# A change to a kernel

A Trainium2 kernel in raw Bass. Each change is traced through the code before it is run; then its result is given, and at the end why.

## The inputs

From the reference program:

~~~python
D_MODEL = 1024
BATCH = 1
SEQ = 512
DEPTH = 1
N_BRANCH = 3
MIX_W = D_MODEL // 2
RWKV_HEAD = 64
RWKV_HEADS = MIX_W // RWKV_HEAD
RWKV_DECAY_RANK = 64
RWKV_A_RANK = 64
RWKV_G_RANK = 128
RWKV_GN_EPS = RWKV_HEAD * 1e-5
S5_GROUP = 16
S5_GROUPS = MIX_W // S5_GROUP
S5_STATE = 64
GLA_HEADS = 4
GLA_DV = MIX_W // GLA_HEADS
GLA_DK = GLA_DV // 2
GLA_GATE_RANK = 16
GLA_GATE_NORM = 16.0
GLA_CHUNK = 64
N_MEM = 256
XA_HEADS = 4
XA_HEAD = D_MODEL // XA_HEADS
D_FF = 2816
CONV_W = 3
NORM_EPS = 1e-6
RWKV_SIZES = (MIX_W, MIX_W, MIX_W, RWKV_DECAY_RANK, RWKV_A_RANK, RWKV_G_RANK)
RWKV_COLS = 3 * MIX_W + RWKV_DECAY_RANK + RWKV_A_RANK + RWKV_G_RANK
S5_COLS = MIX_W
GLA_SIZES = (GLA_HEADS * GLA_DK, GLA_HEADS * GLA_DK, MIX_W, GLA_GATE_RANK, MIX_W)
GLA_COLS = 2 * GLA_HEADS * GLA_DK + 2 * MIX_W + GLA_GATE_RANK
GATE_COLS = N_BRANCH * D_MODEL
IN_SIZES = (RWKV_COLS, S5_COLS, GLA_COLS, GATE_COLS)
N_IN = RWKV_COLS + S5_COLS + GLA_COLS + GATE_COLS
DEPTH_2 = 2
def setup_inputs(seed=0):
    out = dict(first_inputs(seed))
    for name, value in second_inputs(seed + 1).items():
        if name != "x":
            out[name + "_2"] = value
    return out
def setup_inputs(seed=0):
    import zlib
    import numpy as np
    out = dict(_drawn_inputs(seed))
    spreads = {}
    factors = {'rw_w_up': 3.807,
     'rw_a0': 4.933,
     'rw_k_k': 8.0,
     'rw_k_a': 8.0,
     'rw_ln_w': 8.0,
     'rw_ln_b': 8.0,
     's5_a_re': 64.0,
     's5_a_im': 40.856,
     's5_b_re': 58.808,
     's5_b_im': 57.624,
     's5_c_re': 58.96,
     's5_c_im': 57.256,
     's5_log_step': 42.312,
     's5_b_glu': 8.0,
     'gla_norm': 8.0,
     'norm_mem': 8.0,
     'norm_xattn': 8.0,
     'norm_ffn': 3.951,
     'ffn_conv_b': 3.916,
     'ctx_2': 4.053,
     'norm_mix_w_2': 3.673,
     'attn_q_norm_2': 8.0,
     'attn_k_norm_2': 8.0,
     'hgrn_out_norm_2': 6.91,
     'norm_ffn_w_2': 3.218}
    for name, (base, spread) in spreads.items():
        noise = np.random.default_rng([zlib.crc32(name.encode()), seed]).standard_normal(out[name].shape)
        drawn = base * np.exp(spread * noise) if base else spread * noise
        out[name] = __import__('jax').numpy.asarray(drawn.astype(out[name].dtype))
    for name, factor in factors.items():
        out[name] = (out[name] * factor).astype(out[name].dtype)
    return out
~~~

## The kernel

This version passes the check below. Parts that the changes do not touch are left out, as marked.

~~~python
import itertools
import math
from contextlib import ExitStack, contextmanager
import numpy as np
import concourse.bass as bass
from concourse import mybir
from concourse.alu_op_type import AluOpType as ALU
F32 = mybir.dt.float32
F32R = mybir.dt.float32r
ACT = mybir.ActivationFunctionType
AX = mybir.AxisListType
P = 128
# ... lines 13 to 32 left out
ADA_TILES = 2 * 6 * DT
ADA_WIDE = 512
ADA_QUADS = ADA_TILES * P // (4 * ADA_WIDE)
ADA_GROUPS = ADA_QUADS * DT
VECS = [("norm_mix", 8), ("mu", 16), ("w0", 4), ("a0", 4), ("k_k", 4), ("k_a", 4), ("r_k", 4),
        ("ln_w", 4), ("ln_b", 4), ("s5_are", 16), ("s5_aim", 16), ("s5_step", 16), ("s5_d", 4),
        ("b_glu", 4), ("gk_b", 2), ("gla_norm", 1), ("norm_mem", 8), ("norm_xattn", 8),
        ("norm_ffn", 8), ("conv0", FT * 2), ("conv1", FT * 2), ("conv2", FT * 2), ("conv_b", FT * 2),
        ("norm_final", 8), ("c", 16), ("ada_b", 96), ("nmix2", 16), ("nffn2", 16), ("q_norm", 1),
        ("k_norm", 1), ("lb0", 8), ("lb1", 8), ("out_norm", 8), ("final2", 8)]
VCOL, NV = {}, 0
for _n, _w in VECS:
    VCOL[_n] = NV
    NV += _w
CONSTS = [("ident", 128), ("ones", 128), ("pair", 128), ("swap", 128), ("le", 64), ("lt", 64),
          ("lt16", 64), ("gt16", 64), ("gt32", 64), ("gt64", 64), ("id64", 64), ("reset", 768)]
CCOL, NC_ = {}, 0
for _n, _w in CONSTS:
    CCOL[_n] = NC_
    NC_ += _w
RW_SLOTS = (12, 13, 14, 4, 5, 6, 7, 0, 1, 2, 3, 8, 9, 10, 11)
SECTIONS = [("w_rw", 5, 3 * DT * P), ("gates0", 2, 4096), ("branch0", 1, 4096),
            ("w_s5", 1, 4096), ("glu", 1, 2048), ("gates1", 2, 4096), ("branch1", 1, 4096),
            ("w_gla", 3, 4096), ("gates2", 2, 4096), ("branch2", 1, 4096),
            ("w_out", 2, 4096), ("wk", 2, 4096), ("wv", 2, 4096), ("wq", 2, 4096), ("wo", 2, 4096), ("ffn_up", 11, 4096),
            ("ffn_down", 8, FT * P), ("q2", 2, 4096), ("k2", 1, 2048), ("v2", 1, 2048), ("wo2", 2, 4096),
            ("ffn_up2a", 4, 4096), ("ffn_down2a", 8, 8 * P), ("ffn_up2b", 4, 4096), ("ffn_down2b", 8, 8 * P),
            ("ffn_up2c", 3, 4096), ("ffn_down2c", 8, 6 * P), ("hgrn", 2 * DT, 3 * DT * P), ("wo3", 2, 4096),
            ("ffn_up3", 11, 4096), ("ffn_down3", 8, FT * P)]
class Count:
    def __init__(self, sem):
        self.sem, self.base = sem, 0
    def at(self, k, i=None, per=0):
        return self.base + k if i is None else i * per + (self.base + k)
def counted_turn(k, pe):
    pe.sem_inc(k.count("turns_taken").sem, 1)
class Steps:
    def __init__(self, eng, count):
        self.eng, self.sem, self.n, self.i, self.per = eng, count.sem, count.base, None, 0
    def tick(self):
        self.n += 1
        return 1
    def now(self):
        return self.n if self.i is None else self.i * self.per + self.n
    @contextmanager
    def loop(self, n, per):
        start = self.n
        with self.eng.Fori(0, n) as i:
            self.i, self.per = i, per
            yield i
        assert self.n - start == per, (self.n - start, per)
        self.i, self.n = None, start + n * per
class Kernel:
    def __init__(self, nc, dram, out, upto):
        self.nc, self.dram, self.out, self.upto = nc, dram, out, upto
        self.ctx = ExitStack()
        self.counts, self.made = {}, {}
        self.place = {}
        g = 0
        self.stream = []
        for name, n, size in SECTIONS:
            self.place[name] = g
            self.stream += [(name, i, size) for i in range(n)]
            g += n
        self.used = 0
        self.tiles = 0
    def sb(self, name, shape, ctx=None, dtype=F32):
        self.made[name] = self.made.get(name, 0) + 1
        if self.made[name] > 1:
            name += f"_{self.made[name]}"
        return (ctx or self.ctx).enter_context(self.nc.sbuf_tensor(name, shape, dtype))
    def count(self, name):
        if name not in self.counts:
            self.counts[name] = Count(self.ctx.enter_context(self.nc.semaphore(name)))
        return self.counts[name]
    def vec(self, name, t=0, w=1):
        return self.V[:, VCOL[name] + t:VCOL[name] + t + w]
    def const(self, name, a=0, w=None):
        w = dict(CONSTS)[name] if w is None else w
        return self.K[:, CCOL[name] + a:CCOL[name] + a + w]
# ... lines 113 to 119 stand in the diff
    def engine(self, eng, name, ends):
        return Steps(eng, self.count(name))
    def load_slot(self, sp, g):
        name, i, size = self.stream[g]
        sp.dma_start(self.ring[:, g % 2, 0:size], self.dram[name][i]).then_inc(self.slot_loaded[g % 2].sem, 16)
def program(nc, dram, out, park, upto=99):
    k = Kernel(nc, dram, out, upto)
    k.park = park
    with k.ctx:
        build(k)
def build(k):
    nc = k.nc
    k.V = k.sb("vectors", [P, NV])
    k.K = k.sb("constants", [P, NC_])
    k.X = k.sb("residual", [P, DT, T])
    k.ring = k.sb("ring", [P, 2, SLOT])
    k.MOD = k.sb("modulation", [P, ADA_TILES, 2])
    k.root_gain = k.sb("root_of_squared_gain", [P, DT])
    k.BANKS = k.ctx.enter_context(nc.psum_tensor("banks", [P, 8, 512], F32))
    k.PS = [k.BANKS[:, b, :] for b in range(8)]
    k.eps = {x: k.sb(f"eps{n}", [P, 1]) for n, x in enumerate((NORM_EPS, GN_EPS, 1e-12, 1e-5, 1.0, 0.25))}
    k.slot_loaded = [k.count("slot_loaded_even"), k.count("slot_loaded_odd")]
    k.tile_ready = k.count("tile_ready")
    k.emptied = {"vector": k.count("emptied_by_vector"), "scalar": k.count("emptied_by_scalar")}
    for c in k.emptied.values():
        c.base = 8
    k.dve_steps = k.count("vector_steps")
    k.act_steps = k.count("scalar_steps")
    k.pe_steps = k.count("tensor_steps")
    k.pool_steps = k.count("gpsimd_steps")
    inputs_loaded = k.count("inputs_loaded")
    k.arena1 = ExitStack()
    with k.arena1:
        first_block(k, inputs_loaded)
    if k.upto >= 20:
        k.arena2 = ExitStack()
        with k.arena2:
            second_block(k)
    store(k)
def store(k):
    stored, summed = k.count("output_stored"), k.count("squares_summed")
    rooted, made = k.count("result_rooted"), k.count("result_normed")
    with ExitStack() as s:
        RS = k.sb("result_root", [P, L], s)
        with k.stage() as (block, ends):
            @block.scalar
            def _(a):
                e = k.engine(a, "scalar_steps", ends)
                a.wait_ge(summed.sem, summed.base)
                inverse_root(e, RS[:], k.PS[4], 1.0 / D, k.eps[NORM_EPS])
                a.sem_inc(rooted.sem, 1)
                ends["scalar_steps"] = 2
            @block.vector
            def _(v):
                e = k.engine(v, "vector_steps", ends)
                v.wait_ge(rooted.sem, rooted.at(1))
                for t in range(DT):
                    x = k.X[:, t, LAT]
                    v.scalar_tensor_tensor(x, x, k.vec("final2", t), RS[:], ALU.mult, ALU.mult).then_inc(made.sem, 1)
            @block.sync
            def _(sp):
                for t in range(0, DT, 2):
                    sp.wait_ge(made.sem, made.at(t + 2))
                    sp.dma_start(k.out[:, t:t + 2], k.X[:, t:t + 2, LAT]).then_inc(stored.sem, 16)
                sp.wait_ge(stored.sem, 16 * (DT // 2))
class Split:
    def __init__(self, k, name, width, ctx, first=0, tiles=DT):
        self.first = first
        self.hi = k.sb(name + "_high", [P, tiles, width], ctx, F32R)
        self.lo = k.sb(name + "_low", [P, tiles, width], ctx, F32R)
    def at(self, t, cols, rows=slice(0, P)):
        c = slice(cols.start - self.first, cols.stop - self.first)
        return self.hi[rows, t, c], self.lo[rows, t, c]
    def operand(self, cols):
        return lambda kk: self.at(kk, cols)
def low_part(e, out, x, hi):
    e.eng.tensor_tensor(out, x, hi.bitcast(F32), ALU.subtract).then_inc(e.sem, e.tick())
class Place:
    def __init__(self, lay, s, i, n):
        self.lay, self.s, self.i, self.n = lay, s, i, n
# ... lines 200 to 208 left out
        before = sum(1 for x in lay.owner[:n % lay.per_slot + 1] if x == name) + (n // lay.per_slot) * len(mine)
# ... lines 210 to 262 left out
        self.part, self.scale, self.wait = part, scale, wait
# ... lines 264 to 656 left out
        ends.update(squared=DT, squares_added=1, squares_summed=1, prepared=1)
# ... lines 658 to 705 left out
def at(buf, t, a=None, b=None):
    a = 0 if a is None else a
    b = buf.shape[2] if b is None else b
    if isinstance(t, int):
        return buf[:, t, a:b]
    return buf[:, bass.ds(t, 1), a:b].rearrange("p a n -> p (a n)")
# ... lines 712 to 1223 left out
        S = k.sb("s5_gate", [P, MT, L], s)
# ... lines 1225 to 1235 left out
def s5_states(k, U, Y, s):
# ... lines 1237 to 1243 left out
    ANG = k.sb("s5_angles", [P, 2, 2, L], s)
# ... lines 1245 to 1275 left out
    first_turned, first_reduced = k.count("s5_first_turns_ready"), k.count("s5_first_angles_ready")
    def by_tensor(pe, n):
        pass
    def by_gpsimd(g):
        for i in range(2):
            g.wait_ge(first_turned.sem, first_turned.at(i + 1))
            g.tensor_tensor(ANG[:, i], ANG[:, i], RND[:, i], ALU.subtract).then_inc(first_reduced.sem, 1)
    def by_scalar(e, n):
# ... lines 1284 to 1299 left out
        if n == 3:
            a.wait_ge(first_reduced.sem, first_reduced.at(1))
# ... lines 1302 to 1308 left out
            v.wait_ge(done.sem, done.at(1))
            t(w["mag"], w["t0"], re, ALU.mult).then_inc(e.sem, e.tick())
            v.wait_ge(e.sem, e.now())
            t(w["tau"], w["t0"], im, ALU.mult).then_inc(e.sem, e.tick())
            v.wait_ge(e.sem, e.now())
            v.tensor_scalar(w["tau"], w["tau"], 1.0 / (2 * math.pi), None, ALU.mult).then_inc(e.sem, e.tick())
            v.wait_ge(e.sem, e.now())
            v.tensor_scalar(w["t1"], w["tau"], RMID, RMID, ALU.add, ALU.subtract).then_inc(e.sem, e.tick())
            v.wait_ge(e.sem, e.now())
            t(w["tau"], w["tau"], w["t1"], ALU.subtract).then_inc(e.sem, e.tick())
            v.wait_ge(e.sem, e.now())
            v.sem_inc(ready.sem, 1)
            v.wait_ge(done.sem, done.at(2))
            t(w["sn"], w["sn"], w["mag"], ALU.mult).then_inc(e.sem, e.tick())
            v.wait_ge(e.sem, e.now())
            t(w["sh"], w["sh"], w["sh"], ALU.mult).then_inc(e.sem, e.tick())
            v.wait_ge(e.sem, e.now())
            t(w["sh"], w["sh"], w["mag"], ALU.mult).then_inc(e.sem, e.tick())
            v.wait_ge(e.sem, e.now())
            v.tensor_scalar(w["t0"], w["mag"], -1.0, None, ALU.add).then_inc(e.sem, e.tick())
            v.wait_ge(e.sem, e.now())
            v.scalar_tensor_tensor(w["t0"], w["sh"], -2.0, w["t0"], ALU.mult, ALU.add).then_inc(e.sem, e.tick())
            v.wait_ge(e.sem, e.now())
            t(w["den"], re, re, ALU.mult).then_inc(e.sem, e.tick())
            v.wait_ge(e.sem, e.now())
            t(w["t1"], im, im, ALU.mult).then_inc(e.sem, e.tick())
            v.wait_ge(e.sem, e.now())
            t(w["den"], w["den"], w["t1"], ALU.add).then_inc(e.sem, e.tick())
            v.wait_ge(e.sem, e.now())
            v.reciprocal(w["den"], w["den"]).then_inc(e.sem, e.tick())
            v.wait_ge(e.sem, e.now())
            for out, x, y, op in (("fre", re, im, ALU.add), ("fim", im, re, ALU.subtract)):
                t(w["t1"], w["t0"] if op == ALU.add else w["sn"], re, ALU.mult).then_inc(e.sem, e.tick())
                v.wait_ge(e.sem, e.now())
                t(w[out], w["sn"] if op == ALU.add else w["t0"], im, ALU.mult).then_inc(e.sem, e.tick())
                v.wait_ge(e.sem, e.now())
                t(w[out], w["t1"], w[out], op).then_inc(e.sem, e.tick())
                v.wait_ge(e.sem, e.now())
                t(w[out], w[out], w["den"], ALU.mult).then_inc(e.sem, e.tick())
                v.wait_ge(e.sem, e.now())
            v.memset(UP[:], RMID).then_inc(e.sem, e.tick())
            v.memset(DOWN[:], -RMID).then_inc(e.sem, e.tick())
            v.wait_ge(e.sem, e.now())
            v.sem_inc(ready.sem, 1)
        if n == 1:
            re, im, fre, fim = SC[:, 0], SC[:, 1], *(W[x][:].rearrange("p (t a) -> p t a", a=1).to_broadcast([P, ST, 32])
                                                     for x in ("fre", "fim"))
            part = TMP[:].rearrange("p a (t n) -> p a t n", n=32)
            v.wait_ge(fetched.sem, fetched.at(48))
            t(SCN[:, 0], im, fim, ALU.mult).then_inc(e.sem, e.tick())
            t(SCN[:, 1], re, fim, ALU.mult).then_inc(e.sem, e.tick())
            t(part[:, 0], re, fre, ALU.mult).then_inc(e.sem, e.tick())
            t(part[:, 1], im, fre, ALU.mult).then_inc(e.sem, e.tick())
            v.wait_ge(e.sem, e.now())
            t(SC[:, 0], part[:, 0], SCN[:, 0], ALU.subtract).then_inc(e.sem, e.tick())
            t(SCN[:, 0], SCN[:, 0], part[:, 0], ALU.subtract).then_inc(e.sem, e.tick())
            v.scalar_tensor_tensor(SCN[:, 1], SCN[:, 1], -1.0, part[:, 1], ALU.mult, ALU.subtract).then_inc(e.sem, e.tick())
            v.wait_ge(e.sem, e.now())
    linear(k, "w_s5", [k.H.operand(LAT)], keep, on="scalar", fetch=fetch,
           aside=dict(scalar=by_scalar, vector=by_vector, tensor=by_tensor, gpsimd=by_gpsimd),
           more=dict(small_weights_loaded=48, s5_steps_by_scalar=2, s5_steps_by_vector=2, s5_first_turns_ready=2,
                     s5_first_angles_ready=2))
    with k.stage() as (block, ends):
        @block.gpsimd
        def _(g):
            e = k.engine(g, "gpsimd_steps", ends)
            for i in range(2, ST):
                a = ANG[:, i % 2]
                g.wait_ge(turns.sem, turns.at(i - 1))
                g.wait_ge(turned.sem, turned.at(i - 1))
                g.tensor_tensor(a, a, RND[:, i % 2], ALU.subtract).then_inc(e.sem, e.tick())
                g.wait_ge(e.sem, e.now())
                g.sem_inc(angles.sem, 1)
            ends["gpsimd_steps"] = e.n - k.pool_steps.base
        @block.scalar
        def _(a):
            e = k.engine(a, "scalar_steps", ends)
            for i in range(1, ST):
                if i + 1 < ST:
                    turn(e, i + 1, turns)
                if i >= 2:
                    a.wait_ge(angles.sem, angles.at(i - 1))
                    a.wait_ge(turned.sem, turned.at(i - 1))
                table(e, i)
                a.sem_inc(tables.sem, 1)
            for t in range(MT):
                a.wait_ge(gelu.sem, gelu.at(t + 1))
                a.activation(Y[:, t, :], Y[:, t, :], ACT.Gelu_apprx_tanh).then_inc(e.sem, e.tick())
                a.wait_ge(e.sem, e.now())
            ends["scalar_steps"] = e.n - k.act_steps.base
        @block.tensor
        def _(pe):
            def bu(i):
                if i >= 2:
                    pe.wait_ge(driven.sem, driven.at(i - 1))
                r = slice(32 * (i % 4), 32 * (i % 4) + 32)
                for c in range(2):
                    mm = pe.matmul(k.PS[2 * (i % 2) + c][:], SB[r, c, i // 4, :], U[r, i // 4, :])
                mm.then_inc(forced.sem, 1)
            bu(0)
            for i in range(ST):
                if i + 1 < ST:
                    bu(i + 1)
                pe.wait_ge(turned.sem, turned.at(i + 1))
                r = slice(32 * (i % 4), 32 * (i % 4) + 32)
                for n, (w, q) in enumerate(((SC[:, 0], QR[:, 1]), (SCN[:, 0], QI[:, 0]), (SCN[:, 1], QR[:, 0]),
                                            (SCN[:, 1], QI[:, 1]))):
                    mm = pe.matmul(k.PS[4 + i // 4][r, :], w[:, i, :], q, start=(n == 0), stop=(n == 3),
                                   tile_position=(0, 32 * (i % 4)))
                mm.then_inc(summed.sem, 1)
        @block.vector
        def _(v):
            e = k.engine(v, "vector_steps", ends)
            t = v.tensor_tensor
            for i in range(ST):
                if i:
                    v.wait_ge(tables.sem, tables.at(i))
                cs = CS[:, i % 2]
                bre, bim = k.PS[2 * (i % 2)][:], k.PS[2 * (i % 2) + 1][:]
                v.wait_ge(forced.sem, forced.at(i + 1))
                t(IN[:, 0, :], cs[:, 1, :], bre, ALU.mult).then_inc(e.sem, e.tick())
                t(TMP[:, 0, :], cs[:, 0, :], bim, ALU.mult).then_inc(e.sem, e.tick())
                t(IN[:, 1, :], cs[:, 1, :], bim, ALU.mult).then_inc(e.sem, e.tick())
                t(TMP[:, 1, :], cs[:, 0, :], bre, ALU.mult).then_inc(e.sem, e.tick())
                v.wait_ge(e.sem, e.now())
                v.sem_inc(driven.sem, 1)
                t(IN[:, 0, :], IN[:, 0, :], TMP[:, 0, :], ALU.add).then_inc(e.sem, e.tick())
                t(IN[:, 1, :], IN[:, 1, :], TMP[:, 1, :], ALU.subtract).then_inc(e.sem, e.tick())
                v.wait_ge(e.sem, e.now())
                for c in range(2):
                    v.tensor_tensor_scan(Z[:, c, :], W["mag"][:, i:i + 1].to_broadcast([P, L]), IN[:, c, :],
                                         0.0, ALU.mult, ALU.add).then_inc(e.sem, e.tick())
                v.wait_ge(e.sem, e.now())
                if i:
                    v.wait_ge(summed.sem, summed.at(i))
                for c, q in ((0, QR), (1, QI)):
                    t(q[:], cs, Z[:, c:c + 1, :].to_broadcast([P, 2, L]), ALU.mult).then_inc(e.sem, e.tick())
                v.wait_ge(e.sem, e.now())
                v.sem_inc(turned.sem, 1)
            for m in range(MT):
                v.wait_ge(summed.sem, summed.at(4 * m + 4))
                v.scalar_tensor_tensor(Y[:, m, :], U[:, m, :], k.vec("s5_d", m), k.PS[4 + m][:], ALU.mult, ALU.add).then_inc(e.sem, e.tick())
                v.wait_ge(e.sem, e.now())
                v.sem_inc(gelu.sem, 1)
            ends["vector_steps"] = e.n - k.dve_steps.base
        ends.update(turns_ready=ST - 2, angles_ready=ST - 2, tables_ready=ST - 1, drive_used=ST, products_ready=ST,
                    operands_ready=ST, exps_ready=ST, exps_used=MT)
def gla(k, Y, GKD):
    NCK, NP = L // C, L // P
    biased, logged, left, exps = (k.count("gla_" + x) for x in ("gate_biased", "gate_logged", "left_ready", "exps_ready"))
    scaled, made, values = (k.count("gla_" + x) for x in ("operands_scaled", "products_made", "values_turned"))
    fetched, cleared = k.count("small_weights_loaded"), k.count("gla_first_state_cleared")
    evicted = k.emptied["scalar"]
    with ExitStack() as s:
        PG = k.sb("gla_cols", [P, 12, L], s)
        GB = k.sb("gla_decay", [P, 2, L], s)
        KS = k.sb("gla_k_scaled", [P, 2, 2, L], s)
        KI, KL = KS[:, 0], KS[:, 1]
        KT = k.sb("gla_k_tok", [P, NCK, 2, C], s)
        Q = KT[:].rearrange("p c t n -> p (c t n)").rearrange("p (t n) -> p t n", t=2)
        W = k.sb("gla_state_and_v", [P, NCK, 2, 2, P], s)
        R = k.sb("gla_q_and_scores", [P, 2, 2, L], s)
        EE = k.sb("gla_end", [P, 2, NCK], s)
        WG = k.sb("gla_up", [P, 2 * P], s)
        last = GB[:, :, C - 1::C]
        def value_pair(t):
# ... lines 1475 to 1671 left out
        ends.update(gla_updates_made=NCK // 2, gla_states_ready=NCK - 1, gla_outputs_made=4, gla_squares_ready=4,
                    gla_squares_summed=4, gla_roots_ready=4)
# ... lines 1674 to 1948 left out
    def gated(section, rhs, layer, which, parts, kt=DT, tiles=4, back=None, last=True, norms=()):
# ... lines 1950 to 2797 left out
                            v.tensor_scalar(SS[:, d, 0, :], bank(h, ("update", d, 0))[:, 0:P], EC[:, d, c:c + 1], None,
                                            ALU.mult).then_inc(e.sem, e.tick())
# ... lines 2800 to 2986 left out
~~~

## The check

Each version is built for the chip and then run in the instruction-level simulator with its race detector on. The run must end, and the outputs must be finite and agree with the reference within bounds. A version can fail by a data race, a semaphore race, a deadlock, NaN or inf, wrong values, a read of memory that it has not written, or a refusal by the build. The simulator fills memory that was never written with NaN and refuses most reads of bytes that still belong to an earlier tile.

## Change 1, to the kernel above

~~~diff
--- before.py
+++ after.py
@@ -113,7 +113,7 @@
     @contextmanager
     def stage(self):
         ends = {}
-        with self.nc.Block() as block:
+        with self.nc.Block(no_gpsimd_drain=True) as block:
             yield block, ends
         for name, k in ends.items():
             self.count(name).base += k
~~~

### Trace

1. The diff has one hunk. In `stage()`, `self.nc.Block()` becomes `self.nc.Block(no_gpsimd_drain=True)`. It touches the end of every block opened through `stage()`. No buffer, bank, shape, index or semaphore count is edited. The GpSimd drain at the stage's end is switched off, as the argument's name says.

2. Counts. `self.count(name).base += k` still runs after the block on the host side, with the same `ends`. In the S5 linear stage, `s5_first_angles_ready=2` matches two `.then_inc(first_reduced.sem, 1)`. In the next stage `gpsimd_steps` advances by `e.n - k.pool_steps.base`, and with `range(2, ST)` and ST = 16 that is 14, equal to `angles_ready=ST - 2`. No target changes, so no wait becomes unreachable through this hunk.

3. What does the drain cover? The Trainium skill's PSUM page says that a semaphore increment by a sequencer instruction can fire while an engine instruction is in flight, and that a drain waits for the engine to go idle. GpSimd work whose own completion increment is awaited needs no drain. Work whose increment nobody awaits may rest on the block end. Each printed GpSimd write is therefore sorted into one of the two classes.

4. Store stage. It defines scalar, vector and sync bodies only. `sp.wait_ge(stored.sem, 16 * (DT // 2))` covers the output DMAs, which sync issues. No GpSimd operation is present, so this stage is untouched.

5. S5 main stage, GpSimd side. Trip i=2 waits `turns.at(1)` and `turned.at(1)`, subtracts into `ANG[:, 0]`, then executes `g.wait_ge(e.sem, e.now())` and `g.sem_inc(angles.sem, 1)`. Middle trip i=8 uses slot 0 with `turns.at(7)`. Last trip i=15 uses slot 1, waits `turns.at(14)`, and raises angles to 14. Scalar waits `angles.at(i - 1)` before `table(e, i)`: 1 at i=2, 7 at i=8, 14 at i=15. Every write is completed before its signal, including the last, so nothing here needs the drain.

6. S5 linear stage, GpSimd side. `by_gpsimd` runs i=0: it waits `first_turned.at(1)`, subtracts into `ANG[:, 0]` and raises `first_reduced` to 1 on completion. At i=1 it waits `first_turned.at(2)`, subtracts into `ANG[:, 1]` and raises `first_reduced` to 2. No GpSimd wait on its own result follows.

7. Who receives these two? Scalar has `if n == 3: a.wait_ge(first_reduced.sem, first_reduced.at(1))`. That covers slot 0, the operand for table 0. The printed lines hold no wait for `first_reduced.at(2)`. Lines 1284 to 1299 and 1302 to 1308 are left out, and nothing is assumed from them.

8. Is slot 1 read in the next stage? Scalar's first trip there is i=1: `turn(e, 2, turns)`, then `if i >= 2:` skips both waits, then `table(e, 1)`. The body of `table` is left out, but the GpSimd loop and the parity indexing `ANG[:, i % 2]` make its input `ANG[:, 1]`. The read has no semaphore dependency on the second subtraction. With the old block the ordering comes from the GpSimd drain and the barrier.

9. Could another chain order it? Vector's `tables.at(1)` comes after table 1. Tensor's `forced` does not involve GpSimd. GpSimd in the new stage starts with i=2 on slot 0 and raises `angles`, first awaited by scalar at i=2, which is after table 1. Entering the new stage only shows that the GpSimd sequencer reached the block end, and the subtraction may still be writing.

10. Does the barrier itself drain GpSimd? An all-engine barrier may carry its own drain on each engine, in which case the argument would only remove an additional one. The Trainium skill does not say what this argument leaves behind. The printed kernel gives no separate order for slot 1, so this remains the main uncertainty.

11. Slot 0 across the boundary: `turn(e, 2, turns)` rewrites `ANG[:, 0]` after the wait for `first_reduced.at(1)`, so the GpSimd write there is finished. The exposure found here is slot 1, a write on GpSimd against a read on scalar.

12. Weighing: counts and progress hold, and almost all printed GpSimd work is signalled on completion. The exception is the second first-angle subtraction, handed over a stage boundary without a wait. By time it would normally be finished, so values would probably be right, yet a race detector looks for order rather than luck. The forecast is a data race on `ANG[:, 1]`, with a substantial chance that the block's barrier still closes it.

Verdict before the run: it fails with a data race (chance of passing: 42 in 100).

### Result

The version failed with a data race.

~~~text
RaceCondition: Single-core race (core 0)
READ(s5_angles) without proper synchronization with prior op WRITE(s5_angles) which is Pool instruction #9, but this READ is only synchronized with Pool instructions through #8.
Prior Instruction I-4870 :  PL TensorTensor wait:S[s5_first_turns_ready]>=2 out=[dt.float32@s5_angles_set+1024:[[2048, 128], [1, 1024]]] in=[dt.float32@s5_angles_set+1024:[[2048, 128], [1, 1024]], dt.float32@s5_turns_set+1024:[[2048, 128], [1, 1024]]] op=AluOpType.subtract  update:S[s5_first_angles_ready]++1
Current Instruction I-5244 : ACT Activation out=[dt.float32@s5_sin_cos_set+1024:[[2048, 128], [1, 1024]]] in=[dt.float32@s5_angles_set+1024:[[2048, 128], [1, 1024]], 0, 6.2831845, 0] func=ActivationFunctionType.Sin  update:S[scalar_steps]++1
~~~

## Trying a fix

Step 8 found this fault: the unordered READ is I-5244, `table(e, 1)` on slot 1, and the WRITE is I-4870, Pool instruction #9. Scalar is ordered only through #8, the slot 0 subtraction. A repair must make scalar await the second `s5_first_angles_ready` increment.

~~~diff
--- before.py
+++ after.py
@@ -1384,4 +1384,5 @@
         def _(a):
             e = k.engine(a, "scalar_steps", ends)
+            a.wait_ge(first_reduced.sem, first_reduced.base)
             for i in range(1, ST):
                 if i + 1 < ST:
~~~

The linear stage passes `s5_first_angles_ready=2`, which likely raises the base by 2, so the new wait names the second completion increment and `table(e, 1)` follows the write. Both increments come from the finished stage, so no deadlock should arise and no count changes. GpSimd's next write to slot 1 waits for scalar, so it is ordered too. The main risk is a further undrained GpSimd handover in a left-out stage, hidden behind this first report. Chance of passing: 77 in 100.

The patched version passed the check.

The pass confirms that the new wait orders the second subtraction before `table(e, 1)`; the patched version was not run on a chip. The patch cures the fault and keeps the flag. It also holds back `turn(e, 2, turns)`, which gives up that overlap. "A repair must make scalar await the second" increment is too strong: GpSimd could await it and relay a `sem_inc`. That #8 is the slot 0 subtraction, and the base rise, are likely, resting on left-out lines.

## Why change 1 failed

The deciding rule comes from the Trainium skill's PSUM page: a sequencer gets past an engine instruction at dispatch, not at completion. Before the change, the default block end with its GpSimd drain protected the handover of `ANG[:, 1]`. What remains of the block end did not order the pair. A chip has the same unordered pair and could read stale angles; neither version was run on one.

The trace in hindsight. The forecast was right. Steps 7 and 8 decided it and hold. One wording is false. Step 12 says "almost all printed GpSimd work is signalled on completion. The exception is the second first-angle subtraction"; that subtraction also carries `.then_inc(first_reduced.sem, 1)`, as step 6 records, and what is missing is a waiter for 2. The first result settles step 10's doubt, and the patched version's pass agrees: a wait alone was enough, with the drain still off. Step 8 inferred `table`'s input from the indexing, and the message's offset 1024 confirms it. Step 11 rests on the left-out body of `turn`. The counts in step 5 (1, 7, 14) recount correctly.

To carry over. When a block end loses its GpSimd drain, take each GpSimd read and write in the stage and find a wait, direct or relayed, that counts its completion before the first conflicting access in a later stage, especially on early trips whose guard skips the usual waits.
